# A change to a kernel

A Trainium2 kernel in raw Bass for eight cores. Each change is traced through the code before it is run; then its result is given, and at the end why.

## The inputs

From the reference program:

~~~python
D_MODEL = 1024
BATCH = 8
SEQ = 2048
DEPTH = 1
DEC_BATCH = 128
DEC_SEQ = 1
PAST_LEN = 16384
MIX = D_MODEL
POOL_WIDTH = MIX // 2
POOL_WINDOWS = (2, 4, 8, 16)
POOL_GROUPS = len(POOL_WINDOWS)
POOL_GROUP_W = POOL_WIDTH // POOL_GROUPS
POOL_HIST = max(POOL_WINDOWS) - 1
CONV_CH = MIX - POOL_WIDTH
CONV_K = 31
CONV_HIST = CONV_K - 1
IN_COLS = POOL_WIDTH + 2 * CONV_CH
N_MEM = 256
MEM_HEADS = 4
MEM_HEAD_DIM = D_MODEL // MEM_HEADS
D_FF = -(-8 * D_MODEL // (3 * 256)) * 256
EPS = 1e-6
def setup_inputs(seed: int = 0) -> dict:
    key = jax.random.key(seed)
    ks = jax.random.split(key, 32)
    f32 = jnp.float32
    def nrm(k, shape, scale=1.0):
        return jax.random.normal(k, shape, f32) * scale
    def gain(k, shape):
        return 1.0 + 0.05 * jax.random.normal(k, shape, f32)
    return {
        "x_prompt": nrm(ks[0], (BATCH, SEQ, D_MODEL)),
        "x_sample": nrm(ks[1], (DEC_BATCH, DEC_SEQ, D_MODEL)),
        "mem_prompt": nrm(ks[2], (BATCH, N_MEM, D_MODEL)),
        "state_pool": nrm(ks[3], (DEPTH, DEC_BATCH, POOL_HIST, POOL_WIDTH)),
        "state_conv": nrm(ks[4], (DEPTH, DEC_BATCH, CONV_HIST, CONV_CH), 0.5),
        "cache_mem_k": nrm(ks[5], (DEPTH, DEC_BATCH, N_MEM, MEM_HEADS, MEM_HEAD_DIM)),
        "cache_mem_v": nrm(ks[6], (DEPTH, DEC_BATCH, N_MEM, MEM_HEADS, MEM_HEAD_DIM)),
        "g_mix": gain(ks[7], (DEPTH, D_MODEL)),
        "w_in": nrm(ks[8], (DEPTH, D_MODEL, IN_COLS), D_MODEL ** -0.5),
        "pool_map_w": nrm(ks[9], (DEPTH, POOL_GROUPS, POOL_GROUP_W, POOL_GROUP_W), POOL_GROUP_W ** -0.5),
        "pool_map_b": nrm(ks[10], (DEPTH, POOL_WIDTH), 0.02),
        "pool_scale": gain(ks[11], (DEPTH, POOL_WIDTH)),
        "conv_dw_w": nrm(ks[12], (DEPTH, CONV_K, CONV_CH), CONV_K ** -0.5),
        "conv_dw_b": nrm(ks[13], (DEPTH, CONV_CH), 0.02),
        "conv_ln_g": gain(ks[14], (DEPTH, CONV_CH)),
        "conv_ln_b": nrm(ks[15], (DEPTH, CONV_CH), 0.02),
        "w_out": nrm(ks[16], (DEPTH, MIX, D_MODEL), MIX ** -0.5),
        "g_attn": gain(ks[17], (DEPTH, D_MODEL)),
        "g_mem": gain(ks[18], (DEPTH, D_MODEL)),
        "w_q": nrm(ks[19], (DEPTH, D_MODEL, D_MODEL), D_MODEL ** -0.5),
        "w_k": nrm(ks[20], (DEPTH, D_MODEL, D_MODEL), D_MODEL ** -0.5),
        "w_v": nrm(ks[21], (DEPTH, D_MODEL, D_MODEL), D_MODEL ** -0.5),
        "w_o": nrm(ks[22], (DEPTH, D_MODEL, D_MODEL), D_MODEL ** -0.5),
        "g_ffn": gain(ks[23], (DEPTH, D_MODEL)),
        "w_gate": nrm(ks[24], (DEPTH, D_MODEL, D_FF), D_MODEL ** -0.5),
        "w_up": nrm(ks[25], (DEPTH, D_MODEL, D_FF), D_MODEL ** -0.5),
        "w_down": nrm(ks[26], (DEPTH, D_FF, D_MODEL), D_FF ** -0.5),
        "g_final": gain(ks[27], (D_MODEL,)),
    }
~~~

## The kernel

This version passes the check below. Parts that the changes do not touch are left out, as marked.

~~~python
from contextlib import ExitStack
import numpy as np
import concourse.bass as bass
import concourse.mybir as mybir
from concourse.bass_utils import run_bass_kernel_spmd
F32 = mybir.dt.float32
BF16 = mybir.dt.bfloat16
AF = mybir.ActivationFunctionType
ALU = mybir.AluOpType
AX = mybir.AxisListType
D = 1024
SEQ = 2048
# ... lines 13 to 39 left out
STAGE = {e: s for s, es in {
    "sample_sums": ("win_sp", "win_s", "ect", "ect_sum", "cy_s"),
    "softmax_stats": ("mx", "nb", "rc", "mx_s", "nb_s", "rc_s"),
    "norm_rstd": ("lnv", "rstd", "tln", "trs", "s_ln", "s_rstd"),
    "ln_steps": ("ln_mean", "ln_msq", "ln_var", "ln_sub"),
    "pool_head": ("head", "pooled_all"),
    "filled": ("onesf", "g0", "a0", "ones", "qz0", "pz0"),
# ... lines 47 to 56 left out
    def up(self, name, *key, by=1):
        stage = STAGE.get(name, name)
        if stage not in self.sem:
            self.sem[stage] = self.es.enter_context(self.nc.semaphore(stage))
        self.count[stage] = self.count.get(stage, 0) + by
        self.value[(name,) + key] = self.sem[stage], self.count[stage]
        return self.sem[stage], by
    def dma(self, name, *key):
        return self.up(name, *key, by=16)
    def at(self, *key):
        return (None, 1) if self.counting else self.value[key]
# ... lines 68 to 71 left out
        return lambda *a, **k: self
class Banks:
    def __init__(self):
        self.next, self.freed_by, self.of = 0, {}, {}
    def take(self, freed_by, skip=(), tag=None):
        while self.next in skip:
            self.next = (self.next + 1) % 8
        b = self.next
        self.next = (b + 1) % 8
        old = self.freed_by.get(b)
        self.freed_by[b] = freed_by
        self.of[tag or freed_by] = b
        return b, old
def hcol(t):
    return 16 if t == 4 else TILES[t][0]
def norm_cols(key):
    if key[0] == "mem":
        return 0, NMEM
    if key[0] == "n2":
        return ATT[key[1]], 512
    return TILES[key[1]]
NORMS = ([("n1", 0), ("n1", 1), ("n1", 2), ("mem", 0), ("n1", 3), ("n1", 4)] + [("n2", a) for a in range(4)]
         + [("n3", t) for t in FFN_TILES] + [("n4", t) for t in FFN_TILES])
NORM_BEFORE = {k: NORMS[i - 1] for i, k in enumerate(NORMS) if i}
FFN_STEPS = [(bk, t, j) for bk in range(NBK) for t in FFN_TILES for j in range(BLOCKS[bk][1])]
TILE_STEPS = [(bk, t) for bk in range(NBK) for t in FFN_TILES]
# ... lines 98 to 110 stand in the diff
P_BEFORE = {n: max([i for i in range(n) if p_slot(i) == p_slot(n)], default=None) for n in range(NU)}
def build_program():
    nc = bass.Bass("TRN2", target_bir_lowering=False)
    def din(name, shape):
        return nc.dram_tensor(name, list(shape), F32, kind="ExternalInput").ap()
    def dout(name, shape):
        return nc.dram_tensor(name, list(shape), F32, kind="ExternalOutput").ap()
    x_d = din("x", [128, 8, NT])
    mem_d = din("mem", [128, 8, NMEM])
    sp_d = din("sp", [128, 4, 15, NS])
    sc_d = din("sc", [128, 4, 30, NS])
    ck_d = din("ck", [NS, 128, 8, NMEM])
    cv_d = din("cv", [NS, 128, 2, D])
    w_in_d = din("w_in", [128, 12, 8, 128])
    wmap_d = din("wmap", [128, 4, 128])
    w_out_d = din("w_out", [128, 8, D])
    w_q_d = din("w_q", [128, 8, D])
    w_qt_d = din("w_qt", [128, 8, D])
    w_k_d = din("w_k", [128, 8, 8, 128])
    w_v_d = din("w_v", [128, 8, D])
    w_o_d = din("w_o", [128, 8, D])
    w_f_d = din("w_ffn", [22, 128, 3 * D])
    con_d = din("consts", [128, NCON])
    id_d = din("ident", [128, 128])
    y_d = dout("y", [128, 8, NT])
    pp_d = dout("pool_p", [128, 4, 15])
# ... lines 137 to 141 left out
    with ExitStack() as es:
# ... lines 143 to 157 left out
        onesf = buf(101264, 512, F32)
        wmap = buf(101776, 1024, BF16, "p (g d) -> p g d", g=4)
        F = 103168
# ... lines 161 to 177 left out
        mem = buf(F + 87528, 8192, F32, "p (k m) -> p k m", k=8)
# ... lines 179 to 182 left out
        sq = buf(F + 102400, 4096, F32, "p (i x) -> p i x", i=2)
# ... lines 184 to 220 left out
        def bank(i):
            return ps_t[:, i, :]
        def bank16(i):
            return ps_t[:, i, :].bitcast(BF16).rearrange("p (f t) -> p f t", f=8)
        def small(i):
            return ps_t[:, i, 0:128].rearrange("p (k b) -> p k b", k=8)
        def unit_cols(n):
            c0 = ATT[n // 4] + 128 * (n % 4)
            return slice(c0, c0 + 128)
        def j_loads():
            return [(bk, j) for bk, (j0, nj) in enumerate(BLOCKS) for j in range(nj)]
        banks_of = {}
        def B_(*key):
            return banks_of["of"][key]
        def tensor_program(e, S):
            banks = Banks()
            banks_of["of"] = banks.of
            skip = []
            def bank_for(*freed_by, tag=None):
                b, old = banks.take(freed_by, skip, tag)
                if old:
                    e.wait_ge(*S.at(*old))
                return b
            def group(out, pairs):
                n = len(pairs)
                for i, (l, r) in enumerate(pairs):
                    ins = e.matmul(out=out, lhsT=l, rhs=r, start=(i == 0), stop=(i == n - 1))
                return ins
# ... lines 249 to 254 stand in the diff
            def token_sums(at):
                key = ("n2", at)
                b = bank_for("tln", at)
                e.wait_ge(*S.at(adder(key), *key, 7))
                for u in range(4):
                    i = e.matmul(out=bank(b)[:, u:u + 1], lhsT=acc0[:, 128 * u:128 * u + 128], rhs=onesf[:, 0:1], start=True,
                                 stop=True)
                i.then_inc(*S.up("tsum", at))
            def w_in_pair(t, j):
                n, h0 = TILES[t][1], hcol(t)
                rhs = [H[:, k, h0:h0 + n] for k in range(8)]
                if t == 0:
                    e.wait_ge(*S.at("w_in%d" % j))
                b = bank_for("glu", t, j)
                for k in range(8):
                    if j == 0:
                        e.wait_ge(*S.at("h", "n1", t, k))
                    i = e.matmul(out=bank(b)[:, 0:n], lhsT=w_in[:, 2 * j, k, :], rhs=rhs[k], start=(k == 0), stop=(k == 7))
                i.then_inc(*S.up("v_ps", t, j))
                b = bank_for("gr" if late(t) else "sig", t, j)
                group(bank(b)[:, 0:n], [(w_in[:, 2 * j + 1, k, :], rhs[k]) for k in range(8)]).then_inc(*S.up("g_ps", t, j))
            def w_in_a(t):
                n, h0 = TILES[t][1], hcol(t)
                for j in range(4):
                    if t == 0 and j % 2 == 0:
                        e.wait_ge(*S.at("w_in%d" % (4 + j // 2)))
# ... lines 281 to 283 left out
            def pool_map(q):
                for t in QT[q]:
                    n, h0 = TILES[t][1], hcol(t)
                    for g in range(4):
# ... lines 288 to 292 left out
                        e.wait_ge(*S.at("pooled", q, g))
# ... lines 294 to 327 left out
            def memory_rows(js, w, name, ready):
                for j in js:
                    if j % 2 == 0 and name == "k":
                        e.wait_ge(*S.at("w_k%d" % (j // 2)))
                    if j == 0:
                        if name == "v":
                            e.wait_ge(*S.at(ready))
                        e.wait_ge(*S.at("h", "mem", 0, 7))
# ... lines 336 to 338 left out
            def fold_k():
                e.wait_ge(*S.at("w_qt"))
                e.wait_ge(*S.at("KT", 7))
                for d in range(8):
                    for half in range(2):
                        b = bank_for(("Ma", "Mv")[half], d)
                        for hh in range(2):
                            h = 2 * half + hh
                            i = group(bank(b)[:, 256 * hh:256 * hh + 256],
                                      [(w_qt[:, 2 * h + ec, d * 128:(d + 1) * 128], KT[:, 2 * h + ec, :]) for ec in range(2)])
                        i.then_inc(*S.up("M_ps", d, half))
# ... lines 350 to 399 left out
                b = bank_for("pz")
                e.wait_ge(*S.at("p_s"))
                for mc in range(2):
                    i = e.transpose(out=bank16(b)[:, mc, :], in_=p_s[:, mc * 128:mc * 128 + 128], identity=idb)
                i.then_inc(*S.up("ts_ps"))
            def sample_values(k):
                if k == 0:
                    e.wait_ge(*S.at("pz"))
                e.wait_ge(*S.at("kv%d" % ((NS + k) % 3), NS + k))
                vb = ring[:, (NS + k) % 3, :].rearrange("p (c n) -> p c n", c=2)
                for mc in range(2):
                    for h in range(4):
                        i = e.matmul(out=bank(7)[32 * h:32 * h + 16, 256:512], lhsT=pz[:, 2 * h + mc, 16 * k:16 * k + 16],
                                     rhs=vb[:, mc, h * 256:h * 256 + 256], start=(k == 0 and mc == 0),
                                     stop=(k == NS - 1 and mc == 1), skip_group_check=True)
                i.then_inc(*S.up("kv_used", NS + k))
            def sample_o_turn():
                b = bank_for("oT")
                e.wait_ge(*S.at("o_s"))
                for c in range(2):
                    i = e.transpose(out=bank16(b)[:, c, :], in_=o_s[:, c * 128:c * 128 + 128], identity=idb)
                i.then_inc(*S.up("to_ps"))
            def sample_out():
                b = bank_for("xs")
                e.wait_ge(*S.at("oT"))
                for d in range(8):
# ... lines 426 to 444 stand in the diff
            norm_sum(("mem", 0))
            conv(0)
            norm_sum(("n1", 3))
            w_in_a(2)
            ln_sums(0)
            ln_sums(1)
            for j in range(4):
                w_in_pair(3, j)
            pool_map(0)
            conv(1)
# ... lines 455 to 462 stand in the diff
            conv(2)
            w_in_pair(4, 2)
            w_in_pair(4, 3)
            ln_sums(3)
            w_out_part(2, range(8))
            w_in_a(4)
            pool_map(2)
            b = bank_for("s_rstd")
            e.wait_ge(*S.at("s_acc"))
            e.matmul(out=bank(b)[:, 0:NS], lhsT=onesf, rhs=ss[:, 8, :], start=True, stop=True).then_inc(*S.up("s_sum"))
            conv(3)
            w_out_part(3, range(8))
            ln_sums(4)
            memory_rows(range(8), lambda k, j: w_k[:, j, k, :], "k", None)
            pool_map(3)
            token_sums(0)
            fold_k()
            w_out_part(4, range(8))
            b = bank_for("qz")
            e.wait_ge(*S.at("w_q"))
            e.wait_ge(*S.at("h2s"))
            for j in range(8):
                i = group(small(b)[:, j, :], [(w_q[:, k, j * 128:(j + 1) * 128], H[:, k, 0:NS]) for k in range(8)])
            i.then_inc(*S.up("q_ps"))
            for n in range(NU):
                scores(n)
                if n == 0:
                    skip.append(7)
                    banks_of["before_samples"] = banks.freed_by[7]
                if n % 4 == 2 and n >= 6:
                    values((n - 6) // 4)
                if n >= 2:
                    turn(n - 2)
                if n == 1:
                    token_sums(1)
                if n == 4:
                    token_sums(2)
                if n == 6:
                    token_sums(3)
                if n == 2:
                    memory_rows(range(8), lambda k, j: w_v[:, k, j * 128:(j + 1) * 128], "v", "w_v")
                if n == 4:
                    fold_v()
                if n == 10 or n == 14:
                    norm_sum(("n3", 2 if n == 10 else 3))
                if n >= 2:
# ... lines 509 to 533 left out
            for bk, (j0, nj) in enumerate(BLOCKS):
                for t in FFN_TILES:
                    for j in range(nj):
# ... lines 537 to 542 left out
                        if bk == NBK - 1 and j == 0 and t in (4, 1, 0):
                            norm_sum(("n4", FFN_TILES[FFN_TILES.index(t) - 2]))
                        if j == 0 and pending:
                            down(*pending)
                        if bk == 0 and t == 2 and j == 3:
                            norm_sum(("n3", 4))
                        if bk == 0 and t == 3 and j == 1:
                            norm_sum(("n3", 1))
                        if bk == 0:
                            if t == 2 and j >= 2:
                                sample_values(j - 2)
                            if t == 3:
                                sample_values(4 + j)
                            if t == 4 and j < 3:
                                sample_values(10 + 2 * j)
                                sample_values(11 + 2 * j)
                            if t == 4 and j == 4:
                                sample_o_turn()
                            if t == 4 and j == 5:
                                sample_out()
                                skip.clear()
                                banks.freed_by[7] = ("o_s",)
                            if t == 1 and j == 1:
                                norm_sum(("n3", 0))
                    pending = (bk, t, i_tile)
                    i_tile += 1
            down(*pending)
            norm_sum(("n4", 1))
            norm_sum(("n4", 0))
        def scalar_program(e, S):
            def squares(key, k0, k1, ready):
                c0, n = norm_cols(key)
                src = mem if key[0] == "mem" else X
                for k in range(k0, k1):
                    if k == 0:
# ... lines 578 to 584 stand in the diff
            def norm_rstd(key):
                n = norm_cols(key)[1]
                r, s = acc[acc_of(key)][:, 0:n], bank(B_("lnv", *key))[:, 0:n]
                if key[0] == "n1" and late(key[1]):
# ... lines 589 to 595 stand in the diff
                e.activation(out=r, in_=r, func=AF.Exp, scale=-0.5).then_inc(*S.up("rstd", *key))
            def sigmoid(t, j):
                n = TILES[t][1]
                i = GATES.index((t, j))
                if late(t):
                    e.wait_ge(*S.at("gr", t, j))
                    e.activation(out=sg[:, i % 2, 0:n], in_=sg[:, i % 2, 0:n], func=AF.Sigmoid).then_inc(*S.up("sig", t, j))
                else:
                    e.wait_ge(*S.at("g_ps", t, j))
                    e.wait_ge(*S.at("glu", *GATES[i - 2]))
                    e.activation(out=sg[:, i % 2, 0:n], in_=bank(B_("sig", t, j))[:, 0:n], func=AF.Sigmoid).then_inc(
                        *S.up("sig", t, j))
            def a_copies(t):
                c0, n, o = PROMPT[t]
                for j in range(4):
                    e.wait_ge(*S.at("a_ps", t, j))
                    src = bank(B_("a_sb", t, j))
                    if j == 0:
                        e.wait_ge(*S.at("a_halo", Q_OF[t]))
                    e.activation(out=a[:, j, 15 + o:15 + o + n], in_=src[:, c0:c0 + n], func=AF.Copy).then_inc(
                        *S.up("a_sb", t, j))
            def conv_copy(q):
                for c in range(4):
                    e.wait_ge(*S.at("conv_ps", q, c))
                    src = bank(B_("cyv", QT[q][-1], c))
                    if q == 0 and c == 0:
                        e.wait_ge(*S.at("h", "mem", 0, 7))
# ... lines 623 to 672 left out
            def token_rstd(at):
                r = rs16[:, 4 * at:4 * at + 4]
                e.wait_ge(*S.at("tsum", at))
                e.activation(out=r, in_=bank(B_("tln", at))[:, 0:4], func=AF.Ln, scale=1.0 / D, bias=epsc).then_inc(
                    *S.up("tln", at))
                e.wait_ge(*S.at("tln", at))
                e.activation(out=r, in_=r, func=AF.Exp, scale=-0.5, bias=col(C_L16)).then_inc(*S.up("trs", at))
# ... lines 680 to 697 left out
            squares(("n1", 0), 0, 8, [("x0",)])
            norm_rstd(("n1", 0))
            squares(("n1", 1), 0, 8, [("x1",)])
            sigmoid(0, 0)
            norm_rstd(("n1", 1))
            sigmoid(0, 1)
            for i in range(2, 8):
                sigmoid(*GATES[i])
            squares(("n1", 2), 0, 8, [("x2",)])
            norm_rstd(("n1", 2))
            sigmoid(2, 0)
            sigmoid(2, 1)
            sigmoid(2, 2)
            squares(("mem", 0), 0, 8, [("mem",)])
            sigmoid(2, 3)
            norm_rstd(("mem", 0))
            squares(("n1", 3), 0, 8, [("x3",)])
            conv_copy(0)
            norm_rstd(("n1", 3))
            conv_sample()
            ln_squares(0)
            ln_squares(1)
            sigmoid(3, 0)
            ln_rstd(0)
            ln_rstd(1)
            sigmoid(3, 1)
            ln_silu(0)
            sigmoid(3, 2)
            ln_silu(1)
            sigmoid(3, 3)
            mapped(0)
            mapped(1)
            conv_copy(1)
# ... lines 731 to 738 stand in the diff
            sigmoid(4, 1)
            conv_copy(2)
            ln_squares(3)
            sigmoid(4, 2)
            sigmoid(4, 3)
            e.wait_ge(*S.at("xo", 0, 7))
            e.activation(out=ss[:, 0:8, :], in_=X[:, :, 0:NS], func=AF.Square).then_inc(*S.up("s_sq"))
            ln_rstd(3)
            ln_silu(3)
            a_copies(4)
            mapped(3)
            e.wait_ge(*S.at("s_sum"))
            e.activation(out=ss[:, 9, :], in_=bank(B_("s_rstd"))[:, 0:NS], func=AF.Ln, scale=1.0 / D, bias=epsc).then_inc(
                *S.up("s_ln"))
            e.wait_ge(*S.at("s_ln"))
            e.activation(out=ss[:, 9, :], in_=ss[:, 9, :], func=AF.Exp, scale=-0.5).then_inc(*S.up("s_rstd"))
            conv_copy(3)
            ln_squares(4)
            squares(("n2", 0), 0, 4, [("xo", 2, 7)])
            ln_rstd(4)
            memory_copy(range(4), "k", kst, "kv_store")
            ln_silu(4)
            memory_copy(range(4, 8), "k", kst, "kv_store")
            squares(("n2", 0), 4, 8, [])
            mapped(4)
            token_rstd(0)
            e.wait_ge(*S.at("pp"))
            e.wait_ge(*S.at("pooled", 3, 3))
            for d in range(8):
                e.wait_ge(*S.at("M_ps", d, 0))
                e.activation(out=M[:, d, 0:512], in_=bank(B_("Ma", d)), func=AF.Copy).then_inc(*S.up("Ma", d))
                if d % 2:
                    squares(("n2", 1), d - 1, d + 1, [("xo", 3, 7)])
            e.wait_ge(*S.at("cp"))
            e.wait_ge(*S.at("h2s"))
            for n in range(NU):
                exps(n)
                if n >= 2:
                    turned(n - 2)
                if n < 4:
                    squares(("n2", 2), 2 * n, 2 * n + 2, [("xo", 4, 7)])
                if n == 2:
                    token_rstd(1)
                    memory_copy(range(8), "v", vst, "kv_store")
                if n == 4:
                    token_rstd(2)
                    for i8 in range(8):
                        e.wait_ge(*S.at("N_ps", i8, 0))
                        e.activation(out=N[:, i8, 0:512], in_=bank(B_("Na", i8)), func=AF.Copy).then_inc(*S.up("Na", i8))
                if n in (4, 5):
                    squares(("n2", 3), 4 * n - 16, 4 * n - 12, [("xo", 0, 7), ("xo", 1, 7)])
                if n == 6:
                    token_rstd(3)
                for t, n0 in ((2, 7), (3, 11)):
                    if n in (n0, n0 + 1):
                        squares(("n3", t), 4 * (n - n0), 4 * (n - n0) + 4, [("xa", t - 2, 7)])
                    if n == n0 + 3:
                        norm_rstd(("n3", t))
                if n == 15:
                    squares(("n3", 4), 0, 4, [("xa", 2, 7)])
            e.wait_ge(*S.at("nb_s"))
            e.activation(out=p_s, in_=bank(7)[:, 0:256], func=AF.Exp, scale=0.0625, bias=st_s[:, 1:2],
                         accum_out=st_s[:, 2:3]).then_inc(*S.up("ex_s"))
            turned(14)
            for bk, (j0, nj) in enumerate(BLOCKS):
                for i, t in enumerate(FFN_TILES):
                    n = TILES[t][1]
                    for j in range(nj):
                        e.wait_ge(*S.at("gate_ps", bk, t, j))
                        i_step = FFN_STEPS.index((bk, t, j))
# ... lines 809 to 812 left out
                        if bk == 0:
# ... lines 814 to 818 left out
                            if t == 2 and j == 3:
                                norm_rstd(("n3", 4))
                            if t == 2 and j in (4, 5):
                                squares(("n3", 1), 4 * j - 16, 4 * j - 12, [("xa", 3, 7)])
                            if t == 3 and j == 1:
                                norm_rstd(("n3", 1))
# ... lines 825 to 829 left out
                            if t == 1 and j == 1:
                                norm_rstd(("n3", 0))
                        if bk == NBK - 1 and i >= 1 and j >= 1:
                            squares(("n4", FFN_TILES[i - 1]), 2 * j - 2, 2 * j, [("xf", bk, FFN_TILES[i - 1], 7)])
                        if bk == NBK - 1 and i >= 2 and j == 0:
                            norm_rstd(("n4", FFN_TILES[i - 2]))
            squares(("n4", 0), 0, 8, [("xf", NBK - 1, 0, 7)])
            norm_rstd(("n4", 1))
            norm_rstd(("n4", 0))
        def chunk_adds(e, S, key, k1, k2):
            n, name, t = norm_cols(key)[1], adder(key), acc[acc_of(key)]
            for k in range(k1, k2):
                if k == 1:
                    before = acc_before(key)
                    if before:
                        if before[0] == "n2":
                            e.wait_ge(*S.at("tsum", before[1]))
                        elif before[0] == "n1" and late(before[1]):
                            e.wait_ge(*S.at("sum", *before))
                        else:
                            e.wait_ge(*S.at("h", *before, 7))
                else:
                    e.wait_ge(*S.at(name, *key, k - 1))
                e.wait_ge(*S.at("sq", *key, k))
                e.tensor_tensor(out=t[:, 0:n], in0=sq[:, 0, 0:n] if k == 1 else t[:, 0:n], in1=sq[:, k % 2, 0:n],
                                op=ALU.add).then_inc(*S.up(name, *key, k))
        def vector_program(e, S):
            def norm_rows(key, gain, dst, src=None):
# ... lines 858 to 860 left out
                for k in range(8):
                    e.scalar_tensor_tensor(out=dst(k), in0=src[:, k, c0:c0 + n], scalar=col(gain + k),
                                           in1=acc[acc_of(key)][:, 0:n], op0=ALU.mult, op1=ALU.mult).then_inc(
                        *S.up("h", *key, k))
            def h_late(t):
                c0, n = TILES[t]
                e.wait_ge(*S.at("x%d" % t))
                for k in range(8):
                    e.tensor_scalar(out=H[:, k, c0:c0 + n], in0=X[:, k, c0:c0 + n], scalar1=col(C_GMIX + k), scalar2=None,
                                    op0=ALU.mult).then_inc(*S.up("h", "n1", t, k))
# ... lines 871 to 875 left out
            def gate(t, j):
                n, i = TILES[t][1], GATES.index((t, j))
                e.wait_ge(*S.at("g_ps", t, j))
                if j == 0:
                    e.wait_ge(*S.at("rstd", "n1", t))
# ... lines 881 to 900 left out
            def h1(t):
                h0, n = hcol(t), TILES[t][1]
                if t == 4:
                    e.wait_ge(*S.at("o_ps", 1, 7))
                norm_rows(("n1", t), C_GMIX, lambda k: H[:, k, h0:h0 + n])
# ... lines 906 to 912 left out
            def final(t):
                c0, n = TILES[t]
                norm_rows(("n4", t), C_GFIN, lambda k: X[:, k, c0:c0 + n])
            def glu(t, j):
# ... lines 917 to 920 left out
                s = sg[:, GATES.index((t, j)) % 2, :]
# ... lines 922 to 939 left out
            def pooled(q):
                h0 = 16 if q == 0 else hcol(QT[q][0])
                e.wait_ge(*S.at("a_ps", QT[q][-1], 3))
                for g in range(4):
                    w = POOL_W[g]
                    e.wait_ge(*S.at("win", q, g))
                    src, x = pt[:, WIN_AT[g], :], a[:, g, :]
                    e.scalar_tensor_tensor(out=H[:, g, h0:h0 + 512], in0=src[:, 15:527], scalar=1.0 / w, in1=x[:, 15:527],
                                           op0=ALU.mult, op1=ALU.subtract).then_inc(
                        *S.up("pooled" if q else "pooled_all", q, g))
                    if q == 0:
                        if g:
                            e.wait_ge(*S.at("pooled", 0, g - 1))
                        e.tensor_tensor(out=hd, in0=src[:, 15:31], in1=col(C_IC + 16 * g, 16), op=ALU.mult).then_inc(
                            *S.up("head", g))
                        e.wait_ge(*S.at("head", g))
                        e.wait_ge(*S.at("pooled_all", 0, g))
                        e.tensor_tensor(out=H[:, g, 16:32], in0=hd, in1=x[:, 15:31], op=ALU.subtract).then_inc(
                            *S.up("pooled", 0, g))
# ... lines 959 to 1030 left out
                e.wait_ge(*S.at("mx", n, 1))
                e.wait_ge(*S.at("trs", n // 4))
                e.tensor_scalar(out=stat[:, i, 1, :], in0=stat[:, i, 0, :], scalar1=rs16[:, n:n + 1], scalar2=-1.0,
                                op0=ALU.mult, op1=ALU.mult).then_inc(*S.up("nb", n))
            def probabilities(n):
                i = n % 3
                e.wait_ge(*S.at("ex", n, 3))
                e.reciprocal(out=stat[:, i, 3, :], in_=stat[:, i, 2, :]).then_inc(*S.up("rc", n))
                e.wait_ge(*S.at("rc", n))
                for h in range(4):
                    p = pr[p_slot(n)][:, h * 256:(h + 1) * 256]
                    e.tensor_scalar(out=p, in0=p, scalar1=stat[:, i, 3, h:h + 1], scalar2=None, op0=ALU.mult).then_inc(
                        *S.up("prob", n, h))
            def sample_softmax():
                e.wait_ge(*S.at("kv_used", NS - 1))
                e.tensor_reduce(out=st_s[:, 0:1], in_=bank(7)[:, 0:256], axis=AX.X, op=ALU.max).then_inc(*S.up("mx_s"))
                e.wait_ge(*S.at("mx_s"))
                e.tensor_scalar(out=st_s[:, 1:2], in0=st_s[:, 0:1], scalar1=-0.0625, scalar2=None, op0=ALU.mult).then_inc(
                    *S.up("nb_s"))
                e.wait_ge(*S.at("ex_s"))
                e.reciprocal(out=st_s[:, 3:4], in_=st_s[:, 2:3]).then_inc(*S.up("rc_s"))
                e.wait_ge(*S.at("rc_s"))
                e.tensor_scalar(out=p_s, in0=p_s, scalar1=st_s[:, 3:4], scalar2=None, op0=ALU.mult).then_inc(*S.up("p_s"))
            e.wait_ge(*S.at("con"))
            e.tensor_tensor(out=diag.rearrange("p g k j -> p (g k) j"),
                            in0=col(C_WS, 128).unsqueeze(2).to_broadcast([128, 128, 32]),
# ... lines 1057 to 1065 stand in the diff
                glu(*GATES[i - 1])
            glu(1, 3)
            h_late(2)
            chunk_adds(e, S, ("n1", 2), 1, 8)
            gate(2, 0)
# ... lines 1071 to 1085 stand in the diff
            ln_stats(1)
            ln_centre(1)
            glu(3, 0)
            ln_scale(0)
            glu(3, 1)
            ln_scale(1)
            glu(3, 2)
            glu(3, 3)
            out_adds(0, range(4))
# ... lines 1095 to 1106 stand in the diff
            pooled(2)
            glu(4, 3)
            out_adds(2, range(4))
            ln_stats(3)
            ln_centre(3)
            ln_scale(3)
            out_adds(2, range(4, 8))
            e.wait_ge(*S.at("s_sq"))
            e.tensor_reduce(out=ss[:, 8, :], in_=ss[:, 0:8, :].rearrange("p k b -> p b k"), axis=AX.X, op=ALU.add).then_inc(
                *S.up("s_acc"))
            h2(0, [("xo", 2, 7)])
            e.wait_ge(*S.at("s_rstd"))
            e.tensor_tensor(out=ss[:, 0:8, :], in0=X[:, :, 0:NS], in1=ss[:, 9, :].unsqueeze(1).to_broadcast([128, 8, NS]),
                            op=ALU.mult).then_inc(*S.up("s_scaled"))
            e.wait_ge(*S.at("s_scaled"))
# ... lines 1122 to 1130 stand in the diff
            h2(1, [("xo", 3, 7)])
            e.wait_ge(*S.at("pp"))
            for d in range(8):
                e.wait_ge(*S.at("M_ps", d, 1))
                e.tensor_copy(out=M[:, d, 512:1024], in_=bank(B_("Mv", d))).then_inc(*S.up("Mv", d))
            out_adds(4, range(8))
            e.wait_ge(*S.at("q_ps"))
            e.wait_ge(*S.at("qz0"))
            e.tensor_copy(out=qz[:, :, 0:256:17], in_=small(B_("qz"))).then_inc(*S.up("qz"))
            for n in range(NU):
                maxima(n)
                if n >= 1:
                    probabilities(n - 1)
                if n == 0:
                    h2(3, [("o_ps", 4, 7)])
                if n == 1:
                    e.wait_ge(*S.at(*banks_of["before_samples"]))
                    e.memset(bank(7), 0.0).then_inc(*S.up("bank7"))
                if n == 2:
                    memory_cast(range(8), "v", vst, VT)
                if n == 4:
                    for i8 in range(8):
                        e.wait_ge(*S.at("N_ps", i8, 1))
                        e.tensor_copy(out=N[:, i8, 512:1024], in_=bank(B_("Nv", i8))).then_inc(*S.up("Nv", i8))
                if n == 5:
                    h2(2, [("v_ps", 7), ("ln_ps", 4, 1)])
# ... lines 1157 to 1163 left out
            for i_step, (bk, t, j) in enumerate(FFN_STEPS):
                n = TILES[t][1]
                i_tile = 5 * bk + FFN_TILES.index(t)
# ... lines 1167 to 1181 left out
                if bk == NBK - 1 and j == 0 and t in (4, 1, 0):
                    final(FFN_TILES[FFN_TILES.index(t) - 2])
                if j == 0 and pending:
                    ffn_adds(*pending)
                if bk == NBK - 1 and j >= 1 and t != 2:
                    chunk_adds(e, S, ("n4", FFN_TILES[FFN_TILES.index(t) - 1]), max(2 * j - 2, 1), 2 * j)
# ... lines 1188 to 1204 left out
            chunk_adds(e, S, ("n4", 0), 1, 8)
            final(1)
            final(0)
        def gpsimd_program(e, S):
            def windows(q):
                for g in range(4):
# ... lines 1211 to 1221 left out
                    while sh < w:
# ... lines 1223 to 1226 left out
                        if sh == 2:
                            e.wait_ge(*S.at("pooled", q, g - 1))
# ... lines 1229 to 1233 left out
            def a_halo(q):
                e.wait_ge(*S.at("pooled", q - 1, 3))
# ... lines 1236 to 1268 left out
                                    ).then_inc(*S.up("cy_s", c))
            def adds(key, k1, k2):
                chunk_adds(e, S, key, k1, k2)
            def load_kv(i):
                if i >= 3:
                    e.wait_ge(*S.at("kv_used", i - 3))
                src = ck_d[i] if i < NS else cv_d[i - NS]
                e.dma_start(out=ring[:, i % 3, :], in_=src.rearrange("p c n -> p (c n)")).then_inc(*S.dma("kv%d" % (i % 3), i))
            def load_j(bk, j):
                if bk >= 2:
                    e.wait_ge(*S.at("d_ps", bk - 2, 0, 7))
                e.dma_start(out=wj[bk % 2][j], in_=w_f_d[BLOCKS[bk][0] + j]).then_inc(*S.dma("wj%d%d" % (bk % 2, j), bk))
            def load_w_in(i):
                e.dma_start(out=w_in[:, 2 * i:2 * i + 2], in_=w_in_d[:, 2 * i:2 * i + 2]).then_inc(*S.dma("w_in%d" % i))
            load_w_in(0)
            e.memset(onesf, 1.0).then_inc(*S.up("onesf"))
            e.memset(G, 0.0).then_inc(*S.up("g0"))
            e.memset(a[:, :, 0:15], 0.0).then_inc(*S.up("a0"))
            e.memset(ones, 1.0).then_inc(*S.up("ones"))
            e.wait_ge(*S.at("x0"))
            load_w_in(1)
            e.wait_ge(*S.at("w_in0"))
            load_w_in(2)
            e.wait_ge(*S.at("w_in1"))
            load_w_in(3)
            e.wait_ge(*S.at("w_in3"))
# ... lines 1295 to 1300 stand in the diff
            e.dma_start(out=w_out, in_=w_out_d).then_inc(*S.dma("w_out"))
            sample_windows()
            windows(0)
            a_halo(1)
            windows(1)
            a_halo(2)
            windows(2)
            for i in range(4):
                e.wait_ge(*S.at("g_ps", 4, i))
# ... lines 1310 to 1318 stand in the diff
            e.memset(qz, 0.0).then_inc(*S.up("qz0"))
            e.wait_ge(*S.at("conv_ps", 3, 3))
            e.dma_start(out=w_qt, in_=w_qt_d).then_inc(*S.dma("w_qt"))
            adds(("n2", 0), 4, 8)
            e.wait_ge(*S.at("mixb", 4, 3))
            e.wait_ge(*S.at("pooled", 3, 3))
            e.dma_start(out=w_v, in_=w_v_d).then_inc(*S.dma("w_v"))
            adds(("n2", 1), 1, 8)
            e.wait_ge(*S.at("q_ps"))
            e.dma_start(out=w_o, in_=w_o_d).then_inc(*S.dma("w_o"))
            e.wait_ge(*S.at("o_ps", 4, 7))
            for i in range(3):
                load_kv(i)
            for n in range(NU):
                if n < 4:
                    adds(("n2", 2), max(2 * n, 1), 2 * n + 2)
                if n == 3:
                    e.wait_ge(*S.at("v_ps", 7))
                    load_j(0, 0)
                    load_j(0, 1)
                    for i in range(4):
                        e.wait_ge(*S.at("kv_store%d" % i, "v", 4 + i))
                    e.wait_ge(*S.at("VT", 7))
                    e.memset(pz, 0.0).then_inc(*S.up("pz0"))
                if n in (4, 5):
                    adds(("n2", 3), max(4 * n - 16, 1), 4 * n - 12)
                for t, n0 in ((2, 7), (3, 11)):
                    if n in (n0, n0 + 1):
                        adds(("n3", t), max(4 * (n - n0), 1), 4 * (n - n0) + 4)
                if n >= 2:
                    load_kv(n + 1)
                if n == 15:
# ... lines 1351 to 1353 left out
                    adds(("n3", 4), 1, 4)
            load_kv(17)
            load_kv(18)
            adds(("n3", 4), 4, 8)
# ... lines 1358 to 1362 left out
            adds(("n3", 1), 1, 8)
# ... lines 1364 to 1373 left out
            adds(("n3", 0), 1, 8)
# ... lines 1375 to 1377 left out
        def sync_program(e, S):
# ... lines 1379 to 1401 left out
            e.dma_start(out=mem, in_=mem_d).then_inc(*S.dma("mem"))
# ... lines 1403 to 1428 left out
            for t in FFN_TILES:
                c0, n = TILES[t]
                e.wait_ge(*S.at("h", "n4", t, 3))
                e.dma_start(out=y_d[:, 0:4, c0:c0 + n], in_=X[:, 0:4, c0:c0 + n]).then_inc(*S.dma("y_store"))
                e.wait_ge(*S.at("h", "n4", t, 7))
# ... lines 1434 to 1469 left out
def _prep(x_prompt, x_sample, mem_prompt, state_pool, state_conv, cache_mem_k, cache_mem_v,
# ... lines 1471 to 1506 left out
    for c in (range(NCORES) if cores is None else cores):
# ... lines 1508 to 1510 left out
        m["mem"] = _rows(f(mem_prompt[c]).T)
# ... lines 1512 to 1540 left out
~~~

## The check

Each version is built for the chip and then run in the instruction-level simulator with its race detector on. The run must end, and the outputs must be finite and agree with the reference within bounds. A version can fail by a data race, a semaphore race, a deadlock, NaN or inf, wrong values, a read of memory that it has not written, or a refusal by the build. The simulator fills memory that was never written with NaN and refuses most reads of bytes that still belong to an earlier tile.

## Change 1, to the kernel above

~~~diff
--- before.py
+++ after.py
@@ -98,13 +98,15 @@
 GATES = [(0, 0), (0, 1), (1, 0), (1, 1), (0, 2), (1, 2), (0, 3), (1, 3)] + [(t, j) for t in (2, 3, 4) for j in range(4)]
 WIN_AT = (0, 0, 1, 1)
 def adder(key):
-    return "addv" if key[0] in ("n1", "mem", "n4") else "addg"
+    if key in (("n1", 0), ("n1", 1)):
+        return "sums"
+    return "addv" if key[0] in ("n1", "n4") else "addg"
 def late(t):
     return t <= 2
 def acc_of(key):
     return 1 if key == ("n4", 0) else 2 if key[0] == "mem" else 0
 def acc_before(key):
-    before = [k for k in NORMS[:NORMS.index(key)] if acc_of(k) == acc_of(key)]
+    before = [k for k in NORMS[:NORMS.index(key)] if acc_of(k) == acc_of(key) and adder(k) != "sums"]
     return before[-1] if before else None
 def p_slot(n):
     return n % 2 if n < 4 else (2, 0, 1)[(n - 4) % 3]
@@ -249,6 +251,12 @@
             def norm_sum(key):
                 n = norm_cols(key)[1]
                 b = bank_for("lnv", *key)
+                if adder(key) == "sums":
+                    for k in range(8):
+                        e.wait_ge(*S.at("sq", *key, k))
+                        e.matmul(out=bank(b)[:, 0:n], lhsT=onesf, rhs=sq[:, k % 2, 0:n], start=(k == 0), stop=(k == 7)).then_inc(
+                            *S.up("sums", *key, k))
+                    return
                 e.wait_ge(*S.at(adder(key), *key, 7))
                 e.matmul(out=bank(b)[:, 0:n], lhsT=onesf, rhs=acc[acc_of(key)][:, 0:n], start=True, stop=True).then_inc(
                     *S.up("sum", *key))
@@ -426,19 +434,19 @@
                     i = group(small(b)[:, d, :], [(w_o[:, i8, d * 128:(d + 1) * 128],
                                                    oT[:, i8 % 2, 32 * (i8 // 2):32 * (i8 // 2) + 16]) for i8 in range(8)])
                 i.then_inc(*S.up("xs_ps"))
-            w_in_pair(0, 0)
             e.wait_ge(*S.at("onesf"))
             norm_sum(("n1", 0))
+            w_in_pair(0, 0)
             w_in_pair(0, 1)
+            norm_sum(("n1", 1))
             w_in_pair(1, 0)
-            norm_sum(("n1", 1))
             w_in_pair(1, 1)
             for j in (2, 3):
                 w_in_pair(0, j)
                 w_in_pair(1, j)
             for j in range(4):
                 w_in_pair(2, j)
-                if j == 0:
+                if j == 2:
                     norm_sum(("n1", 2))
             w_in_a(0)
             w_in_a(1)
@@ -455,8 +463,8 @@
             w_out_part(0, range(8))
             w_out_part(1, range(8))
             ln_sums(2)
+            norm_sum(("n1", 4))
             w_in_a(3)
-            norm_sum(("n1", 4))
             pool_map(1)
             w_in_pair(4, 0)
             w_in_pair(4, 1)
@@ -578,7 +586,7 @@
                         for r in ready:
                             e.wait_ge(*S.at(*r))
                     if k >= 2:
-                        e.wait_ge(*S.at(adder(key), *key, max(k - 2, 1)))
+                        e.wait_ge(*S.at(adder(key), *key, k - 2 if adder(key) == "sums" else max(k - 2, 1)))
                     elif key in NORM_BEFORE:
                         e.wait_ge(*S.at(adder(NORM_BEFORE[key]), *NORM_BEFORE[key], 7))
                     e.activation(out=sq[:, k % 2, 0:n], in_=src[:, k, c0:c0 + n], func=AF.Square).then_inc(*S.up("sq", *key, k))
@@ -589,7 +597,10 @@
                     r = late_scale[key[1]]
                     if key[1] == 2:
                         s = s.rearrange("p (i x) -> p i x", i=2)
-                e.wait_ge(*S.at("sum", *key))
+                if adder(key) == "sums":
+                    e.wait_ge(*S.at("sums", *key, 7))
+                else:
+                    e.wait_ge(*S.at("sum", *key))
                 e.activation(out=r, in_=s, func=AF.Ln, scale=1.0 / D, bias=epsc).then_inc(
                     *S.up("lnv", *key))
                 e.wait_ge(*S.at("lnv", *key))
@@ -731,8 +742,8 @@
             ln_squares(2)
             squares(("n1", 4), 0, 8, [("x4",)])
             ln_rstd(2)
+            norm_rstd(("n1", 4))
             a_copies(3)
-            norm_rstd(("n1", 4))
             ln_silu(2)
             mapped(2)
             sigmoid(4, 0)
@@ -1057,9 +1068,7 @@
                             in1=col(C_MASK, 32).unsqueeze(1).to_broadcast([128, 128, 32]), op=ALU.mult).then_inc(*S.up("diag"))
             e.tensor_tensor(out=pbs, in0=col(C_PB, 4), in1=col(C_PS, 4), op=ALU.mult).then_inc(*S.up("pbs"))
             h_late(0)
-            chunk_adds(e, S, ("n1", 0), 1, 8)
             h_late(1)
-            chunk_adds(e, S, ("n1", 1), 1, 8)
             gate(0, 0)
             for i in range(1, 8):
                 gate(*GATES[i])
@@ -1071,15 +1080,14 @@
             for j in range(1, 4):
                 gate(2, j)
                 glu(2, j - 1)
-            chunk_adds(e, S, ("mem", 0), 1, 8)
             glu(2, 3)
             a_late(0)
             norm_rows(("mem", 0), C_GMEM, lambda k: mnt[:, k // 2, k % 2, :], src=mem)
             a_late(1)
             chunk_adds(e, S, ("n1", 3), 1, 8)
+            h1(3)
             pooled(0)
             a_late(2)
-            h1(3)
             pooled_sample()
             ln_stats(0)
             ln_centre(0)
@@ -1095,12 +1103,12 @@
             chunk_adds(e, S, ("n1", 4), 1, 4)
             out_adds(0, range(4, 8))
             chunk_adds(e, S, ("n1", 4), 4, 8)
-            pooled(1)
             out_adds(1, range(8))
             ln_stats(2)
             ln_centre(2)
             ln_scale(2)
             h1(4)
+            pooled(1)
             glu(4, 0)
             glu(4, 1)
             glu(4, 2)
@@ -1122,9 +1130,9 @@
             e.tensor_tensor(out=H[:, :, 0:NS], in0=ss[:, 0:8, :], in1=col(C_GATT, 8).unsqueeze(2).to_broadcast([128, 8, NS]),
                             op=ALU.mult).then_inc(*S.up("h2s"))
             out_adds(3, range(8))
-            pooled(3)
             ln_stats(4)
             ln_centre(4)
+            pooled(3)
             memory_cast(range(4), "k", kst, KT)
             ln_scale(4)
             memory_cast(range(4, 8), "k", kst, KT)
@@ -1295,6 +1303,7 @@
             load_w_in(4)
             load_w_in(5)
             sample_conv()
+            adds(("mem", 0), 1, 8)
             e.wait_ge(*S.at("w_in5"))
             e.dma_start(out=wmap, in_=wmap_d).then_inc(*S.dma("wmap"))
             e.dma_start(out=idb, in_=id_d).then_inc(*S.dma("idb"))
@@ -1310,9 +1319,9 @@
                 e.dma_start(out=w_k[:, 2 * i:2 * i + 2], in_=w_k_d[:, 2 * i:2 * i + 2]).then_inc(*S.dma("w_k%d" % i))
             a_halo(3)
             windows(3)
+            adds(("n2", 0), 1, 4)
             e.wait_ge(*S.at("k_ps", 7))
             e.dma_start(out=w_q, in_=w_q_d).then_inc(*S.dma("w_q"))
-            adds(("n2", 0), 1, 4)
             for i in range(4):
                 e.wait_ge(*S.at("kv_store%d" % i, "k", 4 + i))
             e.wait_ge(*S.at("KT", 7))
~~~

### Trace

1. The diff, in order.
 - `adder`: ("n1",0) and ("n1",1) become "sums"; mem moves from "addv" to "addg".
 - `acc_before` skips "sums" keys.
 - `norm_sum`: for "sums" keys, eight accumulating fp32 matmuls read `sq[:, k % 2]` directly into one PSUM bank, each incrementing a new semaphore "sums".
 - Tensor order: norm_sum(n1,0) first, n1,1 after pair (0,1), n1,2 after pair (2,2), n1,4 before w_in_a(3).
 - `squares`: slot-reuse wait is k-2 for "sums". `norm_rstd`: waits ("sums",…,7).
 - Scalar order: norm_rstd(n1,4) before a_copies(3).
 - Vector: chunk_adds for n1,0, n1,1 and mem removed; h1(3) before pooled(0); pooled(1) after h1(4); pooled(3) after ln_centre(4).
 - GpSimd: adds(mem) after sample_conv; adds(n2,0,1..4) before the k_ps wait.

2. Operands of the new matmul. `onesf` has 512 bytes per partition, so 128 fp32 columns; `sq` is F32; both were already used or fed into an fp32 matmul of this shape. Output is at most 512 fp32 columns, one bank. start is on k=0, stop on k=7, and no other matmul is issued between, so one group is open in that bank. The Trainium skill's PSUM page has the first matmul clear the bits and the rest add, which is this loop. `onesf` is covered by `e.wait_ge(*S.at("onesf"))`, still before the first norm_sum.

3. Can scalar overwrite an sq slot that PE still reads? For n1,0: k=0,1 are free; k=2 waits ("sums",n1,0,0), the reader of slot 0; k=5 waits sums 3; k=7 waits sums 5. For n1,1, k=0 and 1 wait `NORM_BEFORE` with adder "sums", index 7, which follows readers 6 and 7 because matmuls complete in order. n1,2 waits ("sums",n1,1,7). mem waits addv n1,2,7, and n1,3 waits ("addg",mem,0,7). PE in turn waits `S.at("sq", *key, k)` for every k. Closed both ways.

4. "sums" is incremented by PE alone, 8 per key, so values run 1..8 then 9..16. PE matmuls finish in program order, so a count names one matmul. "addg" stays with GpSimd; the mem adds chain by their k-1 waits. Part of the STAGE table is left out, so whether another name shares "sums" cannot be seen.

5. acc0 after the removal. ("n1",2) now finds no predecessor, hence no wait at k=1. Who touched acc0 earlier? n1,0 and n1,1 no longer add there, and their `norm_rstd`, being late, writes `late_scale`. Thus n1,2 writes first. n1,3 waits ("sum",n1,2); n1,4 waits h n1,3,7; n2,0 waits h n1,4,7. acc[2] belongs to mem only under `acc_of`.

6. Opening schedule, for deadlock. Banks: lnv(n1,0)=0; pair (0,0)=1,2; (0,1)=3,4; lnv(n1,1)=5; (1,0)=6,7; (1,1)=0,1. The first reuse is bank 0, freed by lnv(n1,0), then bank 1 by glu(0,0). Scalar at squares(n1,1) k=2 needs PE at norm_sum(n1,1), which lies behind pairs (0,0) and (0,1); those need only w_in, h from `h_late(0)`, and fresh banks. Then sigmoid(0,0) needs gr(0,0): gate(0,0) has g_ps(0,0) and rstd n1,0. gate(1,0) needs rstd n1,1, which scalar issues before sigmoid(0,1). It progresses.

7. Tile 2. The sequence continues (0,2)=2,3; (1,2)=4,5; (0,3)=6,7; (1,3)=0,1; (2,0)=2,3; (2,1)=4,5; (2,2)=6,7; lnv(n1,2)=0; (2,3)=1,2. gate(2,0) waits for rstd n1,2, so everything before norm_sum(n1,2) must not need tile-2 gates. Pairs (2,0) to (2,2) reuse banks freed by pairs up to (0,3), and lnv takes bank 0, freed by glu(1,3), which vector issues before `h_late(2)`. Only pair (2,3) wants bank 2 from glu(2,0), and it comes after the sum. No cycle. The number of takes is 27 as before, so later banks are unchanged.

8. adds(mem) on GpSimd. It needs sq mem, which needs scalar through sigmoid(2,2); that depends on tile-2 gates and w_in loads already issued. The delayed wmap, idb and w_out loads serve pool_map, transposes and w_out_part, all later than norm_sum(mem) on PE. `norm_rows(("mem",0))` needs rstd mem; norm_sum(mem) takes bank 3, freed by tile 0's first a copy, from a_late(0), ahead of it on vector. The body of sample_conv is left out.

9. h1(3) before pooled(0). It needs rstd n1,3, behind conv_copy(0) on scalar and conv(0) on PE. conv_copy(0) waits h mem 7, already issued. norm_sum(n1,3) precedes w_in_a(2), so it cannot need a_late(2). h1(3) writes its own tile's H columns, while pooled(0) writes 16:528, away from them. No hazard shows in the printed lines.

10. pooled(1) after h1(4): is there a cycle through `a`? a_copies(3) waits a_halo(2), and a_halo(2) waits `S.at("pooled", q - 1, 3)`, that is pooled(1). pooled(1) follows h1(4), which needs rstd n1,4. With the old scalar order that would loop; the diff puts norm_rstd(n1,4) before a_copies(3). Its sum on PE now comes before w_in_a(3), and the adds for n1,4 precede out_adds(1). ln_scale(2) needs ln_rstd(2), also ahead. PE's pairs (4,0) and (4,1) reuse banks freed by a_copies(3), later than all of these.

11. pooled(3) after ln_centre(4). GpSimd's windows(3) waits ("pooled",3,g-1); adds(n2,0) comes after it. Scalar squares(n2,0) k=2 waits addg 1, and ln_rstd(4) stands behind that. A loop would need ln_centre(4) to depend on ln_rstd(4). The names in stage "ln_steps" are mean, msq, var, sub, so centring appears to need statistics only; its body is left out. ln_stats(4) needs ln_squares(4), which scalar issues first. ln_scale(4) and the casts follow pooled(3). The earlier adds do not need k_ps, w_q or the stores, so moving them removes a wait from the path.

12. Forecast. The riskiest new access is PE reading `sq` while scalar refills it, closed by the k-2 wait and the per-chunk sq wait; the riskiest order is pooled(1) behind h1(4), closed by moving norm_rstd(n1,4). No fault follows from the printed lines; the remainder is left-out code naming old sums, or ln_centre needing rstd. A pass is expected.

Verdict before the run: it passes the check (chance of passing: 85 in 100).

### Result

The version passed the check.

## Why change 1 passed

A near version deadlocked:

~~~text
DeadlockException: Deadlock detected!
simulate(): machine quiescent with 5 timeline(s) still parked — deadlock:
  Core 0: DVE waits for ACT, ACT waits for PL, PL waits for DVE.
  Core 0: DVE is stuck at I-7985 (EventSemaphore, just before kernel.py:873): norm_rstd (Sem122) is 10 and must be >= 12. ACT I-6586 (Activation, kernel.py:604) would add 1, but comes 9 instructions after I-6577, where ACT is stuck; 31 more instructions would add to it.
[cut]
~~~

From that version to this one:

~~~diff
--- before.py
+++ after.py
@@ -464,6 +464,6 @@
             w_out_part(1, range(8))
             ln_sums(2)
+            norm_sum(("n1", 4))
             w_in_a(3)
-            norm_sum(("n1", 4))
             pool_map(1)
             w_in_pair(4, 0)
@@ -484,6 +484,6 @@
             memory_rows(range(8), lambda k, j: w_k[:, j, k, :], "k", None)
             pool_map(3)
+            token_sums(0)
             fold_k()
-            token_sums(0)
             w_out_part(4, range(8))
             b = bank_for("qz")
@@ -743,6 +743,6 @@
             squares(("n1", 4), 0, 8, [("x4",)])
             ln_rstd(2)
+            norm_rstd(("n1", 4))
             a_copies(3)
-            norm_rstd(("n1", 4))
             ln_silu(2)
             mapped(2)
@@ -773,4 +773,5 @@
             squares(("n2", 0), 4, 8, [])
             mapped(4)
+            token_rstd(0)
             e.wait_ge(*S.at("pp"))
             e.wait_ge(*S.at("pooled", 3, 3))
@@ -780,5 +781,4 @@
                 if d % 2:
                     squares(("n2", 1), d - 1, d + 1, [("xo", 3, 7)])
-            token_rstd(0)
             e.wait_ge(*S.at("cp"))
             e.wait_ge(*S.at("h2s"))
~~~

The riskiest move is `pooled(1)` going behind `h1(4)` on VectorE. It makes `pooled(1)` depend on `rstd` for ("n1", 4), which `norm_rows` in `h1(4)` needs. GpSimd's `a_halo(2)` waits `S.at("pooled", q - 1, 3)`, which is `pooled(1)`, and `a_copies(3)` on ScalarE waits `S.at("a_halo", Q_OF[t])`. The change keeps this open by issuing `norm_rstd(("n1", 4))` before `a_copies(3)`.

The near version had those two in the other order, and its message names the ring: DVE waits for ACT, ACT for PL, PL for DVE. The other lines that differ are not in it: the ring has no PE, and `token_rstd(0)` comes after the place where ACT is stuck. The numbers fit. Stage `norm_rstd` gains two per norm (`lnv`, `rstd`), so after n1,0, n1,1, n1,2, mem and n1,3 it stands at 10, and `rstd` of n1,4 is 12. From a stall on the `a_halo` wait, I-6577, come the four copies with three `a_ps` waits and the `sum` wait; the Ln is 9 instructions later, I-6586.

The kernel before the change had the same ScalarE order and was safe because `pooled(1)` stood ahead of `h1(4)`. The deciding rule shows in the message, where the Ln "comes 9 instructions after I-6577, where ACT is stuck": each of these engines takes its instructions in program order, so a wait holds everything behind it. The other new risk, refilling `sq` under the matmuls, is closed by the `k - 2` wait on "sums" and, for the first two chunks of the next norm, by the wait on `NORM_BEFORE`.

On a chip. No chip run of this version is shown, and a pass in the simulator leaves that open.

The trace in hindsight. The forecast was right. Step 10 decided it, naming the ring and the line that opens it, as the near version's message confirms.

Step 7 is false in "so later banks are unchanged": the 27 opening takes match, but `norm_sum(("n1", 4))` now takes its bank before `w_in_a(3)`, so that sum and the tile-3 `a` banks differ from the kernel before.

Steps 9 and 11 rested on left-out lines (tile columns, the body of `ln_centre`), step 8 on the body of `sample_conv`, step 4 on the rest of `STAGE`, and step 10 on `Q_OF` and the banks of pairs (4, j). The pass settles in the simulator that none of these hid a cycle or race.

To carry over. When work is moved later on one engine to sit behind another engine's result, follow its completion through every engine that waits on it, and check that the awaited result is issued ahead of any wait on the moved work.
